# A change to a kernel

A Trainium2 kernel in raw Bass. Each change is traced through the code before it is run; then its result is given, and at the end why.

## The inputs

From the reference program:

~~~python
D_MODEL = 1024
BATCH = 1
SEQ = 512
DEPTH = 2
DEC_BATCH = 1
DEC_SEQ = 512
PAST_LEN = 128
GRID_W = 64
EPS = 1e-6
MLA_HEADS = 8
QK_NOPE = 64
QK_ROPE = 32
V_DIM = 64
Q_LORA = 256
KV_LORA = 256
ROPE_THETA = 10000.0
ATTN_BLOCK = 128
MLA_WIDTH = MLA_HEADS * V_DIM
NA_HEADS = 8
NA_DIM = 64
NA_WIN_H = 8
NA_WIN_W = 16
NA_WIDTH = NA_HEADS * NA_DIM
MIX0_WIDTH = MLA_WIDTH + NA_WIDTH
IN0_SIZES = (Q_LORA, KV_LORA, QK_ROPE, NA_WIDTH, NA_WIDTH, NA_WIDTH, MIX0_WIDTH)
IN0_WIDTH = sum(IN0_SIZES)
ML_HEADS = 4
ML_INNER = 2 * D_MODEL
ML_DIM = ML_INNER // ML_HEADS
ML_CONV = 5
QKV_BLOCK = 4
QKV_NB = ML_INNER // QKV_BLOCK
ML_CHUNK = 128
N_EVEN = (DEPTH + 1) // 2
N_ODD = DEPTH // 2
kernel_name = 'hybrid_mla_natten_mlstm_encoder'
~~~

The reference program's inputs, by name, type and shape:

~~~text
x_prompt: float32 [1, 512, 1024]
x_sample: float32 [1, 512, 1024]
c_prompt: float32 [1, 1024]
c_sample: float32 [1, 1024]
g_norm: float32 [2, 1024]
w_ada: float32 [2, 1024, 3072]
b_ada: float32 [2, 3072]
g_final: float32 [1024]
w_in0: float32 [1, 1024, 3104]
g_qlat: float32 [1, 256]
g_kvlat: float32 [1, 256]
w_uq: float32 [1, 256, 768]
w_ukv: float32 [1, 256, 1024]
na_rpb: float32 [1, 8, 15, 31]
w_out0: float32 [1, 1024, 1024]
w_in1: float32 [1, 1024, 4096]
conv_w: float32 [1, 5, 2048]
conv_b: float32 [1, 2048]
w_q: float32 [1, 512, 4, 4]
w_k: float32 [1, 512, 4, 4]
w_v: float32 [1, 512, 4, 4]
w_gate: float32 [1, 6144, 16]
b_gate: float32 [1, 16]
g_mh: float32 [1, 2048]
skip: float32 [1, 2048]
w_out1: float32 [1, 2048, 1024]
~~~

## The kernel

This version passes the check below. Parts that the changes do not touch are left out, as marked.

~~~python
from collections import namedtuple
import concourse.bass as bass
from concourse import mybir
F32 = mybir.dt.float32
F32R = mybir.dt.float32r
ALU = mybir.AluOpType
ACT = mybir.ActivationFunctionType
AX = mybir.AxisListType
P = 128
D = 1024
T = 512
G = 2
DC = D // P
# ... lines 14 to 24 left out
IC = INNER // P
# ... lines 26 to 33 left out
VA = dict(c=(0, 16), gn=(16, 32), bada=(32, 80), gfin=(80, 88), gq=(88, 90), gkv=(90, 92), convb=(92, 108))
# ... lines 35 to 37 left out
for _n, _w in (("ident", P), ("blk", 32), ("ones", P), ("mf", 1), ("mb", 1), ("eps", 1), ("one", 1), ("mhalf", 1), ("pad", 3),
# ... lines 39 to 46 left out
N_ZEARLY = 3
B_ZEARLY, B_XM, B_Z, B_OUT1 = 33, 33 + N_ZEARLY, 49, 65
B_END = 81
SLOTS = 3
PAIRS = 2
PER_GROUP = dict(
    a_act=4, a_dve=4, b_act=10, b_full=13, b_kn=4, b_kn_act=4, b_kpe=1, b_kpes=7, b_qr=4, b_qr_act=4, b_rs=1, b_kt=1, b_t0=2, b_t1=3, b_v=4, b_vf=4, blk_done=81,
    c_exp=24, c_max=24, c_nrm=24, c_pa=24, c_pd=24, c_pv=24, c_ri=24, c_s=24, c_t=48, d_hi=8, d_o=8, d_tmp=8, e_conv=80, e_xc=16,
    e_xm=16, f_colc=2, f_dve=9, f_pe=3, f_row=4, f_sc=4, fin_ms=1, fin_rs=1, fin_y=8, g_Am=8, g_D=56, g_P=32, g_Pn=16,
    g_ab=128, g_ar=16, g_dve=80, g_fac=32, g_hn=16, g_kf=16, g_kh=16, g_kk=16, g_mv=16, g_num=16, g_ph=16, g_pt=16, g_rs=16,
    g_s=16, g_skx=16, g_t=16, g_tr=16, g_u=16, g_v=16, g_vf=16, g_vh=16, g_xh=16, g_xs=16, h_hi=16, h_lo=16, h_scaled=16,
    kr_done=1, lat_ln=2, lat_ms=2, lat_ready=4, lat_rstd=2, lat_sq=4, ln_done=1, ms_full=2, naqk_hi=8, naqk_lo=8, nav_full=4, nav_out=4,
    nx_add=7, nx_ln=1, nx_ms=1, nx_sq=8, rstd_done=2, sg_done=8, sg_in0=64, sg_in1=64, sg_out0=64, sg_out1=64, shl=0,
    sq_added=14, sq_done=16, t2_band=8, t2_in0=48, t2_in1=48, t2_in2=32, t2_out=128, t2_raw0=64, t2_raw1=64, up_hi=8, up_lo=8, u_hi=16, u_lo=16, u_z=16,
# ... lines 61 to 70 stand in the diff
    sg_kept = nc.dram_tensor("sg_kept", (DC, P, T), F32, kind="Internal").ap()
    x_kept = nc.dram_tensor("x_kept", (P, DC * T), F32, kind="Internal").ap()
    t2_masked = nc.dram_tensor("t2_masked", (HEADS, P, T), F32, kind="Internal").ap()
    sems = {}
    def sem(name):
        if name not in sems:
            sems[name] = nc.alloc_semaphore(name)
        return sems[name]
# ... lines 79 to 81 left out
    def take(n, at=None):
# ... lines 83 to 89 left out
    def take_r(name, n, at=None):
# ... lines 91 to 96 left out
    def cst(name, rows=P):
        a, b = CONST[name]
        return const[0:rows, a:b]
    ident = cst("ident")
    vecA, vecB = take(P), take(P)
    mod = take(2 * 24 * G).rearrange("p (l c g) -> p l c g", l=2, g=G)
    scl = take(2 * DC * G).rearrange("p (l c g) -> p l c g", l=2, g=G)
    siluc = take(DC * G)
    bif = take(2)
    shl = take_r("shl", 2 * G * DC).rearrange("p (k s) -> p k s", s=2 * G)
    zb = take(N_ZEARLY * G)
# ... lines 108 to 111 left out
    xT = chunks(take(DC * T), T)
# ... lines 113 to 116 left out
    whi = take_r("w_hi", PAIRS * DC * P).rearrange("p (s k n) -> p s k n", s=PAIRS, k=DC)
    wlo = take_r("w_lo", PAIRS * DC * P).rearrange("p (s k n) -> p s k n", s=PAIRS, k=DC)
# ... lines 119 to 121 left out
    acc = take(T)
    LAYER = free[0]
# ... lines 124 to 181 left out
    y_rstd = take(T, at=V0)
# ... lines 183 to 199 left out
    sq1 = chunks(take(2 * T, at=L1), T)
    u_H = pair("u_h", LAYER, LAYER + IC * T, n=IC)
# ... lines 202 to 221 left out
    PS = [nc.alloc_psum_tensor(f"ps{n}", [P, 2 * T], F32) for n in range(4)]
    def ps(n):
        return PS[n // 2][:, n % 2 * T:n % 2 * T + T]
    def ps2(n):
        return PS[n][:, :]
    def va(name, n=0):
        return vecA[:, VA[name][0] + n:VA[name][0] + n + 1]
# ... lines 229 to 234 stand in the diff
    TURN_BANK = (5, 6, 6)
    MOD_SET = 7
    N_AT = 4
    groups = []
    def ada_part(p, k, q, n):
        col = 2 * DC * p + 4 * q
        l, c = divmod(col, 3 * DC)
# ... lines 242 to 247 left out
    def ada_step(pe, p, k, parts):
        for q in range(4):
            if p:
                pe.wait_ge(sem(f"ada_in{q // 2}"), 16 * (DC * (p - 1) + k + 1))
            last = pe.matmul(ps(ADA_BANK[p])[32 * q:32 * q + G], siluc[:, G * k:G * k + G], parts[q],
# ... lines 253 to 264 left out
    def ada_add(dve, p):
        dve.wait_ge(sem("ada_T"), p + 1)
        lo = VA["bada"][0] + 2 * DC * p
        o = mod.rearrange("p l c g -> p (l c) g")[:, 2 * DC * p:2 * DC * (p + 1)].rearrange("p (q n) g -> p q n g", q=4)
        src = ps(TURN_BANK[p]).rearrange("p (n q r) -> p q n r", n=4, q=4)[:, :, :, 0:G]
        bias = vecA[:, lo:lo + 2 * DC].rearrange("p (q n) -> p q n", q=4).unsqueeze(3).to_broadcast([P, 4, 4, G])
        dve.tensor_tensor(o, src, bias, ALU.add).then_inc(sem("mod_set"), 1)
        if p != 1:
# ... lines 273 to 275 left out
            for g in range(G):
                dve.scalar_tensor_tensor(scl[:, l, :, g], mod[:, l, DC:2 * DC, g], 1.0, vecA[:, at_gn:at_gn + DC], ALU.add, ALU.mult)\
# ... lines 278 to 281 left out
    def p_sync(sp):
# ... lines 283 to 285 left out
        for k in range(DC):
            if k == 1:
                sp.dma_start(xT, xs[0]).then_inc(sem("xT_in"), 16)
# ... lines 289 to 332 left out
    def p_scalar(act):
# ... lines 334 to 342 left out
        for c in range(DC):
            groups[0].act_h(act, 0, 0, h_A, which=(c,))
            if 2 <= c < 2 + IC - F_LATE:
# ... lines 346 to 348 left out
                act.activation(Gt[:, n], b[:, 0:P], ACT.Copy).then_inc(sem("p_kept"), 1)
                act.activation(BDv[:, n], b[:, P:2 * P], ACT.Copy).then_inc(sem("p_kept"), 1)
                act.activation(Weff[:, 2 * n:2 * n + 2, 0:16], b[:, 2 * P:2 * P + 32].rearrange("p (a n) -> p a n", a=2), ACT.Copy)\
                    .then_inc(sem("p_kept"), 1)
    def p_vector(dve):
# ... lines 354 to 359 left out
        def expand(c):
            for w in range(3):
                a = Araw[:, w, c, :].unsqueeze(1).to_broadcast([P, 32, 4])
                dve.tensor_tensor(X[:, w, c, :].rearrange("p (n i) -> p n i", i=4), a, blk, ALU.mult).then_inc(sem("p_X"), 1)
# ... lines 364 to 410 left out
    def group(g):
        def at(name, n):
            return PER_GROUP[name] * g + n
        def wait_split(pe, b):
            pe.wait_ge(sem("w_lo"), at("w_lo", b + 1))
        def act_split(act, b):
# ... lines 417 to 420 left out
            if n >= PAIRS:
                act.wait_ge(sem("blk_done"), n - PAIRS + 1)
            cols = slice(0, ROPE if b == B_KR else P)
            act.activation(whi[:, n % PAIRS, :, cols], wring[:, n % SLOTS, :, cols], ACT.Copy).then_inc(sem("w_hi"), 1)
        def dve_split(dve, b):
# ... lines 426 to 429 left out
            if b == B_KR:
                dve.tensor_tensor(whi[:, n % PAIRS, :, ROPE:2 * ROPE], wring[:, n % SLOTS, :, 0:ROPE],
                                  whi[:, n % PAIRS, :, 0:ROPE].bitcast(F32), ALU.subtract).then_inc(sem("w_lo"), 1)
# ... lines 433 to 435 left out
        def pair_of(b):
            return (B_END * g + b) % PAIRS
        def stream_weights(sp, consumed_to):
            while streamed[0] < min(B_END * g + consumed_to + PAIRS + SLOTS, B_END * G):
# ... lines 440 to 442 left out
                sp.dma_start(wring[:, n % SLOTS], blocks_in[n % B_END].rearrange("p (k n) -> p k n", k=DC)).then_inc(sem(f"w_in{n % SLOTS}"), 16)
                streamed[0] += 1
        def three(pe, o, stationary, moving, first, final):
            pe.matmul(o, stationary[0], moving[0], start=first, stop=False)
            pe.matmul(o, stationary[0], moving[1], start=False, stop=False)
            return pe.matmul(o, stationary[1], moving[0], start=False, stop=final)
        def pool_squares(pool, n, sqb):
            for c in range(DC - 1):
                pool.wait_ge(sem("sq_done"), at("sq_done", DC * (n - 1) + c + 1))
                if c == 0:
                    pool.tensor_copy(acc, sqb[:, 0]).then_inc(sem("sq_added"), 1)
                else:
                    pool.wait_ge(sem("sq_added"), at("sq_added", (DC - 1) * (n - 1) + c))
                    pool.tensor_tensor(acc, acc, sqb[:, c % 2], ALU.add).then_inc(sem("sq_added"), 1)
        def pe_mean_square(pe, n, bank, sqb):
            pe.wait_ge(sem("sq_added"), at("sq_added", (DC - 1) * n))
            pe.matmul(ps(bank), cst("ones"), acc, start=True, stop=False)
            pe.wait_ge(sem("sq_done"), at("sq_done", DC * n))
            pe.matmul(ps(bank), cst("ones"), sqb[:, (DC - 1) % 2], start=False, stop=True).then_inc(sem("ms_full"), 1)
        def dve_h(dve, n, l, h, src, splits={}, which=range(DC + 1)):
            for c in which:
# ... lines 464 to 470 left out
                if c >= 1:
                    k = c - 1
                    dve.wait_ge(sem("h_hi"), at("h_hi", DC * n + k + 1))
                    dve.scalar_tensor_tensor(h[1][:, k], htmp[:, k % 2], mod[:, l, k, g:g + 1], h[0][:, k].bitcast(F32),
                                             ALU.add, ALU.subtract).then_inc(sem("h_lo"), 1)
        def act_h(act, n, l, h, which=range(DC)):
            for c in which:
                act.wait_ge(sem("h_scaled"), at("h_scaled", DC * n + c + 1))
                act.activation(h[0][:, c], htmp[:, c % 2], ACT.Identity, bias=mod[:, l, c, g:g + 1]).then_inc(sem("h_hi"), 1)
        def pe_project_two(pe, b, outs, src, h_use):
            steps = [(e, k) for k in range(DC - 2) for e in range(2)] + [(0, DC - 2), (0, DC - 1), (1, DC - 2), (1, DC - 1)]
            for e, k in steps:
# ... lines 483 to 488 left out
                if k == DC - 1:
                    last.then_inc(sem("blk_done"), 1)
        def pe_project(pe, b, out_ap, src):
# ... lines 492 to 495 left out
            last.then_inc(sem("blk_done"), 1)
        def pe_project_narrow(pe, b, out_ap, src):
            wait_split(pe, b)
            for k in range(DC):
                for n in range(2):
                    last = pe.matmul(out_ap[0:2 * ROPE], whi[:, pair_of(b), k, 0:2 * ROPE], src[n][:, k],
                                     start=(k == 0 and n == 0), stop=(k == DC - 1 and n == 1))
            last.then_inc(sem("blk_done"), 1)
        def n_square(act, src, c):
            if c >= 2:
                act.wait_ge(sem("nx_add"), at("nx_add", c - 1))
            act.activation(nsq[:, c % 2], src[:, c], ACT.Square).then_inc(sem("nx_sq"), 1)
        def n_gpsimd(pool):
            for c in range(DC - 1):
# ... lines 510 to 512 left out
                else:
                    pool.wait_ge(sem("nx_add"), at("nx_add", c))
                    pool.tensor_tensor(nacc, nacc, nsq[:, c % 2], ALU.add).then_inc(sem("nx_add"), 1)
        def n_tensor(pe, bank):
            pe.wait_ge(sem("nx_add"), at("nx_add", DC - 1))
            pe.matmul(ps(bank), cst("ones"), nacc, start=True, stop=False)
            pe.wait_ge(sem("nx_sq"), at("nx_sq", DC))
            pe.matmul(ps(bank), cst("ones"), nsq[:, (DC - 1) % 2], start=False, stop=True).then_inc(sem("nx_ms"), 1)
        def n_rstd(act, bank):
            act.preload_act_table(ACT.Ln)
            act.wait_ge(sem("nx_ms"), at("nx_ms", 1))
            act.activation(rstd, ps(bank), ACT.Ln, bias=cst("eps"), scale=1.0 / D).then_inc(sem("nx_ln"), 1)
            act.wait_ge(sem("nx_ln"), at("nx_ln", 1))
            act.activation(rstd, rstd, ACT.Exp, scale=-0.5).then_inc(sem("rstd_done"), 1)
        def fin_tensor(pe, bank):
            pe.wait_ge(sem("sq_added"), at("sq_added", (DC - 1) * 2))
            pe.matmul(ps(bank), cst("ones"), acc, start=True, stop=False)
            pe.wait_ge(sem("sq_done"), at("sq_done", DC * 2))
            pe.matmul(ps(bank), cst("ones"), sq1[:, (DC - 1) % 2], start=False, stop=True).then_inc(sem("ms_full"), 1)
        def fin_rstd(act, bank):
            act.preload_act_table(ACT.Ln)
            act.wait_ge(sem("ms_full"), at("ms_full", 2))
            act.activation(y_rstd, ps(bank), ACT.Ln, bias=cst("eps"), scale=1.0 / D).then_inc(sem("fin_ms"), 1)
            act.wait_ge(sem("fin_ms"), at("fin_ms", 1))
            act.activation(y_rstd, y_rstd, ACT.Exp, scale=-0.5).then_inc(sem("fin_rs"), 1)
        def fin_scale(dve, j):
            dve.wait_ge(sem("fin_rs"), at("fin_rs", 1))
            dve.wait_ge(sem("x_gfin"), at("x_gfin", j + 1))
            dve.tensor_tensor(xT[:, j], xT[:, j], y_rstd, ALU.mult).then_inc(sem("fin_y"), 1)
# ... lines 542 to 547 stand in the diff
                sp.dma_start(uq, up_q).then_inc(sem("up_in"), 16)
                sp.dma_start(ukv, up_kv).then_inc(sem("up_in"), 16)
            def bias_tables(h):
                if h < HEADS:
                    if h >= 2:
                        sp.wait_ge(sem("t2_band"), at("t2_band", h - 1))
                    src = bass.AP(tensor=rpb_pad.tensor, offset=h * BLK_W * RPB_R * 2 * BLK_W,
# ... lines 555 to 559 left out
            for b in range(B_OUT0):
                if b == 1:
                    if g == 0:
                        sp.wait_ge(sem("p_fold"), IC)
                    else:
                        sp.wait_ge(sem("blk_done"), B_END * g + 1)
# ... lines 566 to 570 left out
                stream_weights(sp, b + 1)
                if g and 5 <= b < 5 + DC:
                    groups[g - 1].fin_out(sp, b - 5)
# ... lines 574 to 581 left out
            stream_weights(sp, B_OUT0)
        def a_gpsimd(pool):
# ... lines 584 to 587 left out
            band = cst("band").rearrange("p (b c) -> p b c", b=2).unsqueeze(2).to_broadcast(parts)
            edge = cst("edge").unsqueeze(2).unsqueeze(3).to_broadcast(parts)
# ... lines 590 to 600 left out
        def a_tensor(pe):
# ... lines 602 to 622 left out
            for b in range(B_OUT0):
                if b == B_NAQK + 4:
                    for n in range(2):
                        if n == 1 and g:
                            pe.wait_ge(sem("fin_ms"), g)
                        pe.wait_ge(sem("lat_sq"), at("lat_sq", 2 * (n + 1)))
                        for c in range(2):
                            last = pe.matmul(ps(5 + n), cst("ones"), lsq[:, 2 * n + c], start=(c == 0), stop=(c == 1))
                        last.then_inc(sem("lat_ms"), 1)
                if b == 0 and g:
                    pe.wait_ge(sem("x_upd"), at("x_upd", -4))
# ... lines 634 to 660 left out
        def a_vector(dve):
            for b in range(B_OUT0):
                if b < B_NAQK and b % 2:
                    dve.wait_ge(sem("blk_done"), at("blk_done", b + 1))
# ... lines 665 to 672 left out
                if B_NAV <= b < B_KR and b % 2:
                    dve.wait_ge(sem("blk_done"), at("blk_done", b + 1))
# ... lines 675 to 704 left out
        def a_scalar(act):
            def nav_evict(c):
                act.wait_ge(sem("nav_full"), at("nav_full", c + 1))
                act.activation(nav[:, :, 2 * c:2 * c + 2], ps(7 if c % 2 else 4).rearrange("p (m h d) -> p m h d", m=TM, h=2),
                               ACT.Copy).then_inc(sem("nav_out"), 1)
            for b in range(B_OUT0):
                if b == 3 and g:
                    groups[g - 1].fin_rstd(act, FIN_BANK)
                if b == B_NAQK + 2:
                    for c in range(4):
                        act.wait_ge(sem("a_dve" if c % 2 else "a_act"), at("a_dve" if c % 2 else "a_act", c // 2 + 1))
                        act.activation(lsq[:, c], lat[:, c], ACT.Square).then_inc(sem("lat_sq"), 1)
                if b == B_NAV:
                    for n in range(2):
                        act.wait_ge(sem("lat_ms"), at("lat_ms", n + 1))
                        act.activation(lnl[:, n], ps(5 + n), ACT.Ln, bias=cst("eps"), scale=1.0 / LAT)\
                            .then_inc(sem("lat_ln"), 1)
                    for n in range(2):
                        act.wait_ge(sem("lat_ln"), at("lat_ln", n + 1))
                        act.activation(lrs[:, n], lnl[:, n], ACT.Exp, scale=-0.5).then_inc(sem("lat_rstd"), 1)
                if b < B_NAQK and b % 2 == 0:
                    act.wait_ge(sem("blk_done"), at("blk_done", b + 1))
                    act.activation(lat[:, b], ps(b % 4), ACT.Copy).then_inc(sem("a_act"), 1)
                if B_NAQK <= b < B_NAV:
                    n = b - B_NAQK
                    act.wait_ge(sem("blk_done"), at("blk_done", b + 1))
# ... lines 731 to 734 left out
                    else:
                        act.activation(nak[0][:, n - 4], ps(b % 4), ACT.Copy).then_inc(sem("naqk_hi"), 1)
                if B_NAV <= b < B_KR and b % 2 == 0:
                    act.wait_ge(sem("blk_done"), at("blk_done", b + 1))
                    act.activation(by_block(navT[:, (b - B_NAV) % 2]), in_blocks(ps(b % 4)), ACT.Copy).then_inc(sem("a_act"), 1)
                if b == B_KR:
                    act.wait_ge(sem("blk_done"), at("blk_done", b + 1))
                    act.activation(kr[0:2 * ROPE], ps(b % 4)[0:2 * ROPE], ACT.Copy).then_inc(sem("kr_done"), 1)
                if b >= B_GATE:
                    c = b - B_GATE
                    act.wait_ge(sem("blk_done"), at("blk_done", b + 1))
                    if c == 0 and g:
                        act.wait_ge(sem("fin_y"), DC * g)
# ... lines 748 to 753 left out
                if B_GATE <= b < B_GATE + 4:
                    if b == B_GATE:
                        act.wait_ge(sem("up_in"), at("up_in", 32))
                        if g:
                            act.wait_ge(sem("y_out"), 16 * DC * g)
# ... lines 759 to 761 left out
                    for n in (b - B_GATE, b - B_GATE + 4):
                        act.activation(up_pieces[n][1], up_pieces[n][0], ACT.Copy).then_inc(sem("up_hi"), 1)
# ... lines 764 to 767 left out
        def b_scalar(act):
            for n in range(2):
                act.wait_ge(sem("b_full"), at("b_full", J_QPE + n + 1))
                act.activation(qpe[:, n], b_bank(J_QPE + n), ACT.Copy, scale=QS).then_inc(sem("b_act"), 1)
# ... lines 772 to 777 left out
            for h in range(4, HEADS):
                lo = 32 * (h % 4)
                act.activation(qcat[64:96, h], t0[lo:lo + 32, 1], ACT.Copy).then_inc(sem("b_qr_act"), 1)
            for p in range(2, 4):
                act.wait_ge(sem("b_full"), at("b_full", J_KN + p + 1))
                for e in range(2):
                    act.activation(kcat[0:64, 2 * p + e], b_bank(J_KN + p)[64 * e:64 * e + 64], ACT.Copy).then_inc(sem("b_kn_act"), 1)
            if g == 0:
                act.wait_ge(sem("mod_set"), MOD_SET)
                act.activation(shl[:, :, 0:G], mod[:, 1, 0:DC, :], ACT.Copy).then_inc(sem("shl"), 1)
        def b_vector(dve):
# ... lines 789 to 794 left out
            dve.tensor_tensor(t0[0:ROPE, 2], b_bank(J_KR)[ROPE:2 * ROPE], cst("cos")[ROPE:2 * ROPE], ALU.mult).then_inc(sem("b_kt"), 1)
            dve.tensor_tensor(t1[0:ROPE, 2], b_bank(J_KR)[0:ROPE], cst("sin", ROPE), ALU.mult).then_inc(sem("b_t1"), 1)
            dve.wait_ge(sem("b_t1"), at("b_t1", 1))
            dve.wait_ge(sem("b_kt"), at("b_kt", 1))
            dve.tensor_tensor(kcat[64:96, 0], t0[0:32, 2], t1[0:32, 2], ALU.add).then_inc(sem("b_kpe"), 1)
            for k in range(2):
                dve.wait_ge(sem("b_full"), at("b_full", J_QR + k + 1))
                dve.tensor_tensor(t1[:, k], b_bank(J_QR + k), cst("sin"), ALU.mult).then_inc(sem("b_t1"), 1)
                dve.wait_ge(sem("b_t1"), at("b_t1", 2 + k))
                dve.wait_ge(sem("b_t0"), at("b_t0", 1 + k))
                if k:
                    dve.tensor_tensor(t0[:, 1], t0[:, 1], t1[:, 1], ALU.add).then_inc(sem("b_rs"), 1)
                else:
                    for h in range(4):
                        lo = 32 * h
                        dve.tensor_tensor(qcat[64:96, h], t0[lo:lo + 32, 0], t1[lo:lo + 32, 0], ALU.add).then_inc(sem("b_qr"), 1)
# ... lines 811 to 815 left out
        def b_gpsimd(pool):
            for n in range(2):
                pool.wait_ge(sem(f"sg_out{n}"), at(f"sg_out{n}", 16 * (DC // 2)))
            for k in range(2):
                pool.wait_ge(sem("b_act"), at("b_act", k + 1))
                pool.tensor_tensor(t0[:, k], qpe[:, k], cst("cos"), ALU.mult).then_inc(sem("b_t0"), 1)
# ... lines 822 to 854 left out
        def attention_pair(j):
            if j >= MLA_END:
                return HEADS + j - MLA_END, 0
            quad, e = divmod(j, 2)
# ... lines 859 to 865 left out
        def c_sync(sp):
            def bias(h):
# ... lines 868 to 890 left out
        def c_tensor(pe):
# ... lines 892 to 901 left out
            def score_pair(j):
                u, half = attention_pair(j)
# ... lines 904 to 922 left out
            def score_quad(j):
                u, half = attention_pair(j)
# ... lines 925 to 953 left out
            def values_of_two(j):
                u, half = attention_pair(j)
# ... lines 956 to 1011 left out
        def c_vector(dve):
# ... lines 1013 to 1015 left out
            for i in range(HALVES + 7):
# ... lines 1017 to 1023 left out
                if i < HALVES:
                    u, half = attention_pair(i)
# ... lines 1026 to 1101 left out
                    pe.wait_ge(sem("x_upd"), at("x_upd", j - 3))
# ... lines 1103 to 1107 left out
                last.then_inc(sem("blk_done"), 1)
# ... lines 1109 to 1112 left out
                pe.wait_ge(sem("x_upd"), at("x_upd", 5 + Z_BANK[c]))
                if c == 0 and g == 0:
                    pe.wait_ge(sem("x_upd"), at("x_upd", 7))
# ... lines 1116 to 1126 left out
                last.then_inc(sem("blk_done"), 1)
# ... lines 1128 to 1132 left out
                dve.wait_ge(sem("blk_done"), at("blk_done", B_OUT0 + j + 1))
# ... lines 1134 to 1136 left out
                    .then_inc(sem("x_upd"), 1)
# ... lines 1138 to 1147 left out
                act.wait_ge(sem("x_upd"), at("x_upd", j + 1))
                act.activation(y_E[0][:, j], xT[:, j], ACT.Copy, scale=scl[:, 1, j, g:g + 1]).then_inc(sem("y_hi"), 1)
                if j >= 2:
                    act.wait_ge(sem("sq_added"), at("sq_added", j - 1))
                act.activation(sq[:, j % 2], xT[:, j], ACT.Square).then_inc(sem("sq_done"), 1)
# ... lines 1153 to 1155 left out
            sp.wait_ge(sem("x_upd"), at("x_upd", DC))
# ... lines 1157 to 1172 left out
        def pe_first_two(pe):
            for e, part in ((0, range(6)), (1, range(4)), (0, (6, 7)), (1, range(4, DC))):
# ... lines 1175 to 1180 left out
                if k == DC - 1:
                    last.then_inc(sem("blk_done"), 1)
        def act_up(act):
            act.preload_act_table(ACT.Ln)
            act.wait_ge(sem("ms_full"), at("ms_full", 1))
            act.activation(rstd, ps(MS_BANK), ACT.Ln, bias=cst("eps"), scale=1.0 / D).then_inc(sem("ln_done"), 1)
            act.wait_ge(sem("ln_done"), at("ln_done", 1))
            act.activation(rstd, rstd, ACT.Exp, scale=-0.5).then_inc(sem("rstd_done"), 1)
            def early_silu(c):
                act.wait_ge(sem("z_norm"), at("z_norm", c + 1))
                act.activation(sz[:, c % 2], sz[:, c % 2], ACT.Silu, bias=zb[:, G * c + g:G * c + g + 1]).then_inc(sem("z_sg"), 1)
# ... lines 1192 to 1200 left out
            for c in range(IC):
                act.wait_ge(sem("blk_done"), at("blk_done", B_XM + c + 1))
                act.activation(xm[:, c], up_bank(c), ACT.Copy).then_inc(sem("e_xm"), 1)
# ... lines 1204 to 1208 left out
        def act_silu(act, c):
            act.wait_ge(sem("e_conv"), at("e_conv", TAPS * (c + 1)))
            act.activation(xc[:, c], yconv[:, c % 2], ACT.Silu, bias=va("convb", c)).then_inc(sem("e_xc"), 1)
        def dve_up(dve):
# ... lines 1213 to 1215 left out
            if g == 0:
                dve.wait_ge(sem("blk_done"), at("blk_done", B_XM))
                parts = ps(BIAS_BANK)[:, 0:2 * N_ZEARLY * G].rearrange("p (e s r) -> p e r s", s=2, r=G)
                dve.tensor_reduce(zb.rearrange("p (e r) -> p e r", r=G), parts, AX.X, ALU.add).then_inc(sem("z_bias"), 1)
            def early_z(c):
                dve.wait_ge(sem("blk_done"), at("blk_done", B_ZEARLY + c + 1))
                if c >= 2:
                    dve.wait_ge(sem(f"z_out{c % 2}"), at(f"z_out{c % 2}", 16 * (c // 2)))
                dve.tensor_tensor(sz[:, c % 2], ps(Z_BANK[c]), rstd, ALU.mult).then_inc(sem("z_norm"), 1)
            for c in range(2):
                early_z(c)
            for c in range(IC):
# ... lines 1228 to 1234 left out
                dve.tensor_scalar(y, src, vb("convw", 2 * IC + c), None, ALU.mult).then_inc(sem("e_conv"), 1)
                for n, t in enumerate((0, 1, 3, 4)):
# ... lines 1237 to 1239 left out
                    dve.scalar_tensor_tensor(y[:, lo:hi], src[:, lo + d:hi + d], vb("convw", t * IC + c),
                                             y[:, lo:hi], ALU.mult, ALU.add).then_inc(sem("e_conv"), 1)
# ... lines 1242 to 1253 left out
        def pe_gate_sum(pe):
            pe.wait_ge(sem("f_sc"), at("f_sc", 1))
            pe.matmul(ps(GATE_BANK)[0:40], cst("sel"), gate_part, start=True, stop=True).then_inc(sem("f_pe"), 1)
# ... lines 1257 to 1260 left out
        def e_sync(sp):
# ... lines 1262 to 1308 left out
            sp.dma_start(xT.rearrange("p c w -> p (c w)"), x_kept).then_inc(sem("x_back"), 16)
            z_back(3, (2, 3))
            stream_weights(sp, B_END)
        def e_gpsimd(pool):
# ... lines 1313 to 1329 left out
            def norm_factors(h, m):
                n = 4 * h + m
                pool.wait_ge(sem("g_mv"), at("g_mv", n + 1))
                pool.tensor_scalar(hln[:, m:m + 1], mv[:, m, 1:2], cst("eps"), None, ALU.add).then_inc(sem("g_fac"), 1)
                pool.wait_ge(sem("g_fac"), at("g_fac", 2 * n + 1))
                pool.tensor_tensor(hrs[:, m:m + 1], hln[:, m:m + 1], cst("mhalf"), ALU.pow).then_inc(sem("g_fac"), 1)
# ... lines 1336 to 1338 left out
            def times_z(h):
                for c in range(HC):
# ... lines 1341 to 1343 left out
                    pool.tensor_tensor(xc[:, n], xc[:, n], sz[:, n % 2], ALU.mult).then_inc(sem("u_z"), 1)
# ... lines 1345 to 1373 left out
        def e_tensor(pe):
# ... lines 1375 to 1409 left out
            def scores(h, part):
                pe.wait_ge(sem("g_xs"), at("g_xs", 4 * h + 4))
                for i in part:
                    if h > 0:
                        pe.wait_ge(sem("g_P"), at("g_P", 8 * (h - 1) + 2 * (i + 1)))
                    for c in range(HC):
                        if i == 0:
                            pe.wait_ge(sem("g_kk"), at("g_kk", 4 * h + c + 1))
                        last = three(pe, ps(i), (xcs[0][:, c, i * P:(i + 1) * P], xcs[1][:, c, i * P:(i + 1) * P]),
# ... lines 1419 to 1438 left out
            def values(h):
                pe.wait_ge(sem("g_v"), at("g_v", 4 * h + 4))
                for m in range(TM):
                    for s in range(TM):
                        if m == 0:
                            pe.wait_ge(sem("g_pt"), at("g_pt", 4 * h + s + 1))
                        last = three(pe, ps(4 + m), (pts[0][:, s, m * P:(m + 1) * P], pts[1][:, s, m * P:(m + 1) * P]),
                                     (Vs[0][:, s], Vs[1][:, s]), s == 0, s == TM - 1)
                    last.then_inc(sem("g_num"), 1)
            def back(h):
                pe.wait_ge(sem("g_hn"), at("g_hn", 4 * h + 4))
                for c in range(HC):
                    if h + 1 < ML_H:
                        pe.wait_ge(sem("g_v"), at("g_v", 4 * (h + 1) + c + 1))
                    for m in range(TM):
# ... lines 1454 to 1461 stand in the diff
                    pe.wait_ge(sem("g_u"), at("g_u", IC))
                wait_split(pe, b)
                for k in range(DC):
                    c = half * DC + k
                    pe.wait_ge(sem("u_lo"), at("u_lo", c + 1))
                    last = three(pe, ps(j), (whi[:, pair_of(b), k], wlo[:, pair_of(b), k]),
                                 (u_H[0][:, c], u_H[1][:, c]), c == 0, c == IC - 1)
                last.then_inc(sem("blk_done"), 1)
# ... lines 1470 to 1502 left out
            for b in range(B_TAIL + 1, B_END):
                if b == B_TAIL + N_AT + 2 and g + 1 < G:
                    groups[g + 1].n_tensor(pe, 7)
                if b == B_TAIL + 8 and g + 1 < G:
                    pe.wait_ge(sem("nx_ln"), g + 1)
                out1(b)
        def e_scalar(act):
            def hi_keys(h):
                for c in range(HC):
# ... lines 1512 to 1516 left out
                    act.activation(kks[0][:, c], ps(c + (4 if h else 0)), ACT.Copy).then_inc(sem("g_kh"), 1)
            def hi_values(h):
                for i, n in enumerate(V_ORDER[h]):
                    act.wait_ge(sem("g_vf"), at("g_vf", 4 * h + i + 1))
                    act.activation(Vs[0][:, n], ps(4 + n), ACT.Copy).then_inc(sem("g_vh"), 1)
            def decay(h, i):
# ... lines 1523 to 1528 left out
                for d in range(2):
# ... lines 1530 to 1534 left out
                    if hi > lo:
                        act.activation(sl[:, lo:hi], Abc[:, d, lo:hi], ACT.Exp, bias=a).then_inc(sem("g_D"), 1)
            def normalise(h, m):
                act.wait_ge(sem("g_rs"), at("g_rs", 4 * h + m + 1))
                act.activation(xm[:, h * HC + m], ps(4 + m), ACT.Identity, bias=hrs[:, 4 + m:5 + m],
                               scale=hrs[:, m:m + 1]).then_inc(sem("g_hn"), 1)
            def hi_u(h, part=range(HC)):
                act.wait_ge(sem("g_tr"), at("g_tr", 4 * h + 4))
                for c in part:
                    n = h * HC + c
                    act.wait_ge(sem("u_z"), at("u_z", n + 1))
                    act.activation(u_H[0][:, n], xc[:, n], ACT.Copy).then_inc(sem("u_hi"), 1)
# ... lines 1547 to 1550 left out
            for c in range(N_ZEARLY, IC):
                if c == N_ZEARLY:
                    act_silu(act, IC - 1)
                if c == F_PART:
                    act.wait_ge(sem("f_pe"), at("f_pe", 1))
                    act.activation(gate_part, ps(GATE_BANK), ACT.Copy).then_inc(sem("f_sc"), 1)
                act.wait_ge(sem("blk_done"), at("blk_done", B_Z + c + 1))
# ... lines 1558 to 1562 left out
                if c == F_PART + 1:
                    act.wait_ge(sem("f_row"), at("f_row", 1))
                    act.activation(gE, gE, ACT.Exp, scale=-1.0).then_inc(sem("f_sc"), 1)
                    act.wait_ge(sem("f_sc"), at("f_sc", 2))
                    act.activation(gE, gE, ACT.Ln, bias=cst("one", 8)).then_inc(sem("f_sc"), 1)
                if c == F_PART + 1:
                    hi_keys(0)
                if c == F_A + 1:
                    act.wait_ge(sem("f_row"), at("f_row", 4))
                    act.activation(gE, gE, ACT.Exp, scale=-1.0).then_inc(sem("f_sc"), 1)
# ... lines 1573 to 1580 left out
            for h in range(ML_H):
# ... lines 1582 to 1584 left out
                for s in range(TM):
                    act.wait_ge(sem("g_t"), at("g_t", 4 * h + s + 1))
                    act.activation(pts[0][:, s], ps(4 + s), ACT.Copy).then_inc(sem("g_ph"), 1)
# ... lines 1588 to 1605 left out
            for b in range(B_TAIL + 1, B_END):
                n = b - B_TAIL
                if g + 1 < G and n > N_AT:
                    if n == N_AT + 2:
                        groups[g + 1].n_rstd(act, 7)
                    if N_AT + 3 <= n < N_AT + 3 + DC:
                        groups[g + 1].act_h(act, 0, 0, h_A, (n - N_AT - 3,))
                act_split(act, b + PAIRS)
                if n == 1:
                    hi_u(ML_H - 1, (2, 3))
                if g + 1 < G and n <= N_AT:
                    if n == 1:
                        act.wait_ge(sem("xn_in"), 16 * (g + 1))
# ... lines 1619 to 1625 stand in the diff
                    act.activation(sq1[:, j % 2], xT[:, j], ACT.Square).then_inc(sem("sq_done"), 1)
                    act.wait_ge(sem("sq_done"), at("sq_done", DC + j + 1))
                    act.activation(xT[:, j], xT[:, j], ACT.Copy, scale=va("gfin", j)).then_inc(sem("x_gfin"), 1)
        def e_vector(dve):
            dves, gates = [0], [0]
            def link(ins):
                dves[0] += 1
# ... lines 1633 to 1638 left out
            def blend(o, fwd, bwd):
                chain(dve.tensor_scalar(o, fwd, cst("mf", 8), None, ALU.mult))
                chain(dve.scalar_tensor_tensor(o, bwd, cst("mb", 8), o, ALU.mult, ALU.add))
            def gate_rows():
                dve.memset(gOnes, 1.0)
                dve.wait_ge(sem("f_pe"), at("f_pe", 2))
                chain(dve.tensor_scalar(gF, ps(GATE_BANK)[32:40], bif[0:8, 1:2], None, ALU.add))
                dve.scalar_tensor_tensor(gE, gF, -1.0, gF, ALU.mult, ALU.max).then_inc(sem("f_row"), 1)
                dve.tensor_scalar(gI, ps(GATE_BANK)[0:8], bif[0:8, 0:1], None, ALU.add).then_inc(sem("f_row"), 1)
            def forget_sums():
                dve.wait_ge(sem("f_sc"), at("f_sc", 3))
                chain(dve.scalar_tensor_tensor(gF, gF, 0.0, gE, ALU.min, ALU.subtract))
                dve.tensor_tensor_scan(gB, gOnes, gF, 0.0, ALU.mult, ALU.add)
                chain(dve.tensor_tensor_scan(gR[:, ::-1], gOnes, gF[:, ::-1], 0.0, ALU.mult, ALU.add))
                blend(gB, gB, gR)
            def running_maxima():
# ... lines 1655 to 1657 left out
                dve.tensor_tensor_scan(gI, gOnes, gA, 0.0, ALU.mult, ALU.max)
                chain(dve.tensor_tensor_scan(gR[:, ::-1], gOnes, gA[:, ::-1], 0.0, ALU.mult, ALU.max))
                blend(gI, gI, gR)
                dve.tensor_tensor(gE, gB, gI, ALU.add).then_inc(sem("f_row"), 1)
            def gate_columns():
                dve.wait_ge(sem("f_pe"), at("f_pe", 3))
                src = ps(GATE_BANK)[:, 0:64].rearrange("p (m k r) -> p m k r", m=4, k=2)
                dve.tensor_scalar(cols[:, :, 0], src[:, :, 0], -1.0, None, ALU.mult).then_inc(sem("f_colc"), 1)
# ... lines 1666 to 1676 left out
            def weights(h, i):
# ... lines 1678 to 1681 left out
                for d in range(2):
                    lo, hi = reach(d, i)
                    dve.scalar_tensor_tensor(sl[d][:, lo:hi], ps(i)[:, lo:hi], ML_D ** -0.5, sl[d][:, lo:hi],
                                             ALU.mult, ALU.mult, accum_out=den[:, i, d:d + 1]).then_inc(sem("g_P"), 1)
# ... lines 1686 to 1699 left out
                dve.scalar_tensor_tensor(Pn[:, i, lo:hi], sl[1][:, lo:hi], r[:, 1:2], Pn[:, i, lo:hi],
                                         ALU.mult, ALU.add).then_inc(sem("g_Pn"), 1)
# ... lines 1702 to 1778 left out
            lo_u(ML_H - 1, (2, 3))
            dve.wait_ge(sem("x_back"), at("x_back", 16))
            for b in range(B_TAIL + 2, B_END):
                n = b - B_TAIL
                if g + 1 < G and N_AT + 3 <= n < N_AT + 4 + DC:
                    if n == N_AT + 3:
                        dve.wait_ge(sem("rstd_done"), 2 * (g + 1) + 1)
# ... lines 1786 to 1797 stand in the diff
        @block.sync
        def _(sp):
            p_sync(sp)
# ... lines 1801 to 1809 stand in the diff
            for group_ in groups:
                group_.a_gpsimd(pool)
                group_.e_gpsimd(pool)
        @block.tensor
        def _(pe):
            p_tensor(pe)
# ... lines 1816 to 1837 stand in the diff
    def put(name, v, rows=P):
        a, b = CONST[name]
        c[0:rows, a:b] = v
    put("ident", np.eye(P))
    perm = np.zeros((P, P))
    for b in range(0, P, 32):
        for m in range(16):
# ... lines 1845 to 1848 left out
    put("ones", 1.0)
# ... lines 1850 to 1862 left out
    put("eps", EPS)
# ... lines 1864 to 1873 left out
def vectors(a):
# ... lines 1875 to 1881 left out
    for tile, name, key in ((VA, "gn", "g_norm"), (VA, "bada", "b_ada"), (VA, "gfin", "g_final"), (VA, "gq", "g_qlat"),
# ... lines 1883 to 1886 left out
def blocks(w_in0, w_out0, w_in1, w_out1):
# ... lines 1888 to 1891 left out
    for b in range(B_END):
# ... lines 1893 to 1908 left out
        else:
            j, half = out1_block(b)
# ... lines 1911 to 1915 left out
    both = np.concatenate([w[..., a:e].reshape(2, P, -1) for a, e in parts], axis=2)
# ... lines 1917 to 1953 left out
~~~

## The check

Each version is built for the chip and then run in the instruction-level simulator with its race detector on. The run must end, and the outputs must be finite and agree with the reference within bounds. A version can fail by a data race, a semaphore race, a deadlock, NaN or inf, wrong values, a read of memory that it has not written, or a refusal by the build. The simulator fills memory that was never written with NaN and refuses most reads of bytes that still belong to an earlier tile.

## Change 1, to the kernel above

~~~diff
--- before.py
+++ after.py
@@ -61,10 +61,14 @@
     up_in=32, w_lo=81, x_back=16, x_gfin=8, x_out=16, x_upd=16, y_hi=8, y_lo=8, z_bias=0, z_in0=128, z_in1=128, z_norm=3,
     z_out0=128, z_out1=128, z_sg=16)
 Group = namedtuple("Group", "a_sync a_gpsimd a_tensor a_scalar a_vector e_sync e_gpsimd e_tensor e_scalar e_vector act_split dve_split stream_weights"
-                           " dve_h act_h n_square n_gpsimd n_tensor n_rstd fin_tensor fin_rstd fin_scale fin_out")
+                           " dve_h act_h n_square n_gpsimd n_tensor n_rstd fin_tensor fin_rstd fin_scale fin_out last_tensor last_out")
 def out1_block(b):
-    quad, n = divmod(b - B_OUT1, 8)
-    return 4 * quad + n % 4, n // 4
+    n = b - B_OUT1
+    if n < 8:
+        return n % 4, n // 4
+    if n < 14:
+        return 4 + (n - 8) % 3, (n - 8) // 3
+    return DC - 1, n - 14
 def trunk(nc, xs, rows_in, fold_in, w_ada, blocks_in, up_q, up_kv, rpb_pad, const_in, out):
     a_rows = nc.dram_tensor("a_rows", (2 * ML_H, T), F32, kind="Internal").ap()
     z_kept = nc.dram_tensor("z_kept", (IC, P, T), F32, kind="Internal").ap()
@@ -229,6 +233,7 @@
     def vb(name, n=0):
         return vecB[:, VB[name][0] + n:VB[name][0] + n + 1]
     streamed = [0]
+    COL_HALVES = (slice(0, T // 2), slice(T // 2, T))
     ADA_STEPS = 2 * DC
     ADA_AT = {b: s for s, b in enumerate((1, 3, 4, 6, 7, 9, 10, 12, 14, 15, 17, 18, 20, 21, 22, 23))}
     ADA_BANK = (7, 7, 5)
@@ -542,6 +547,36 @@
         def fin_out(eng, j):
             eng.wait_ge(sem("fin_y"), at("fin_y", j + 1))
             eng.dma_start(out[g, j * P:(j + 1) * P, :], xT[:, j]).then_inc(sem("y_out"), 16)
+        def last_tensor(pe, bank, part):
+            t = COL_HALVES[part]
+            pe.wait_ge(sem("sq_added"), at("sq_added", (DC - 1) * 2))
+            pe.matmul(ps(bank)[:, t], cst("ones"), acc[:, t], start=True, stop=False)
+            pe.wait_ge(sem("sq_done"), at("sq_done", DC * 2 + part))
+            pe.matmul(ps(bank)[:, t], cst("ones"), sq1[:, (DC - 1) % 2, t], start=False, stop=True).then_inc(sem("ms_full"), 1)
+        def last_square(act, part):
+            t, j = COL_HALVES[part], DC - 1
+            act.wait_ge(sem("x_upd"), at("x_upd", 2 * DC + part))
+            act.wait_ge(sem("sq_added"), at("sq_added", (DC - 1) + j - 1))
+            act.activation(sq1[:, j % 2, t], xT[:, j, t], ACT.Square).then_inc(sem("sq_done"), 1)
+            act.wait_ge(sem("sq_done"), at("sq_done", 2 * DC + part))
+            act.activation(xT[:, j, t], xT[:, j, t], ACT.Copy, scale=va("gfin", j)).then_inc(sem("x_gfin"), 1)
+        def last_rstd(act, bank, part):
+            t = COL_HALVES[part]
+            act.wait_ge(sem("ms_full"), at("ms_full", 2 + part))
+            act.activation(y_rstd[:, t], ps(bank)[:, t], ACT.Ln, bias=cst("eps"), scale=1.0 / D).then_inc(sem("fin_ms"), 1)
+            act.wait_ge(sem("fin_ms"), at("fin_ms", 1 + part))
+            act.activation(y_rstd[:, t], y_rstd[:, t], ACT.Exp, scale=-0.5).then_inc(sem("fin_rs"), 1)
+        def last_scale(dve, part, js):
+            t = COL_HALVES[part]
+            dve.wait_ge(sem("fin_rs"), at("fin_rs", 1 + part))
+            for j in js:
+                dve.wait_ge(sem("x_gfin"), at("x_gfin", j + 1 + (part if j == DC - 1 else 0)))
+                dve.tensor_tensor(xT[:, j, t], xT[:, j, t], y_rstd[:, t], ALU.mult).then_inc(sem("fin_y"), 1)
+        def last_out(sp):
+            for part, t in enumerate(COL_HALVES):
+                for j in range(DC):
+                    sp.wait_ge(sem("fin_y"), at("fin_y", DC * part + j + 1))
+                    sp.dma_start(out[g, j * P:(j + 1) * P, t], xT[:, j, t]).then_inc(sem("y_out"), 16)
         FIN_BANK = 6
         def a_sync(sp):
             def latent_weights():
@@ -1454,8 +1489,22 @@
                         last = pe.transpose(ps(4 + c)[:, m * P:(m + 1) * P],
                                             xm[:, h * HC + m, c * P:(c + 1) * P], ident)
                     last.then_inc(sem("g_tr"), 1)
+            def last_columns(pe, part):
+                t = COL_HALVES[part]
+                for c in range(IC):
+                    b = B_END - 2 + c // DC
+                    if part == 0 and c % DC == 0:
+                        wait_split(pe, b)
+                    last = three(pe, ps(DC - 1)[:, t], (whi[:, pair_of(b), c % DC], wlo[:, pair_of(b), c % DC]),
+                                 (u_H[0][:, c, t], u_H[1][:, c, t]), c == 0, c == IC - 1)
+                    if part == 1 and c == 5:
+                        last_tensor(pe, FIN_BANK, 0)
+                last.then_inc(sem("blk_done"), 1)
             def out1(b):
                 j, half = out1_block(b)
+                if g == G - 1 and b >= B_END - 2:
+                    last_columns(pe, b - (B_END - 2))
+                    return
                 if j < 4:
                     pe.wait_ge(sem("g_P"), at("g_P", 8 * ML_H))
                 else:
@@ -1619,7 +1668,12 @@
                     for c in range(2 * n - 2, 2 * n):
                         groups[g + 1].n_square(act, x_next, c)
                 j, half = out1_block(b)
-                if half:
+                if g == G - 1 and b >= B_END - 2:
+                    part = b - (B_END - 2)
+                    act.preload_act_table(ACT.Ln)
+                    last_square(act, part)
+                    last_rstd(act, FIN_BANK, part)
+                elif half:
                     act.wait_ge(sem("x_upd"), at("x_upd", DC + j + 1))
                     if j >= 2:
                         act.wait_ge(sem("sq_added"), at("sq_added", (DC - 1) + j - 1))
@@ -1786,12 +1840,23 @@
                     groups[g + 1].dve_h(dve, 0, 0, h_A, x_next, which=(n - N_AT - 3,))
                 dve_split(dve, b + PAIRS)
                 j, half = out1_block(b)
-                if half:
+                if g == G - 1 and b >= B_END - 2:
+                    part = b - (B_END - 2)
+                    t = COL_HALVES[part]
+                    if part:
+                        last_scale(dve, 0, range(4))
+                    dve.wait_ge(sem("blk_done"), at("blk_done", b + 1))
+                    dve.scalar_tensor_tensor(xT[:, j, t], ps(j)[:, t], mod[:, 1, 16 + j, g:g + 1], xT[:, j, t], ALU.mult, ALU.add)\
+                        .then_inc(sem("x_upd"), 1)
+                    if part:
+                        last_scale(dve, 0, range(4, DC))
+                        last_scale(dve, 1, range(DC))
+                elif half:
                     dve.wait_ge(sem("blk_done"), at("blk_done", b + 1))
                     dve.scalar_tensor_tensor(xT[:, j], ps(j), mod[:, 1, 16 + j, g:g + 1], xT[:, j],
                                              ALU.mult, ALU.add).then_inc(sem("x_upd"), 1)
         return Group(a_sync, a_gpsimd, a_tensor, a_scalar, a_vector, e_sync, e_gpsimd, e_tensor, e_scalar, e_vector, act_split, dve_split,
-                     stream_weights, dve_h, act_h, n_square, n_gpsimd, n_tensor, n_rstd, fin_tensor, fin_rstd, fin_scale, fin_out)
+                     stream_weights, dve_h, act_h, n_square, n_gpsimd, n_tensor, n_rstd, fin_tensor, fin_rstd, fin_scale, fin_out, last_tensor, last_out)
     groups.extend(group(g) for g in range(G))
     LAST = groups[G - 1]
     with nc.Block() as block:
@@ -1801,9 +1866,8 @@
             for group_ in groups:
                 group_.a_sync(sp)
                 group_.e_sync(sp)
-            for j in range(DC):
-                LAST.fin_out(sp, j)
-            sp.wait_ge(sem("y_out"), 16 * DC * G)
+            LAST.last_out(sp)
+            sp.wait_ge(sem("y_out"), 16 * DC * (G + 1))
         @block.gpsimd
         def _(pool):
             groups[0].n_gpsimd(pool)
@@ -1816,22 +1880,19 @@
             for group_ in groups:
                 group_.a_tensor(pe)
                 group_.e_tensor(pe)
-            LAST.fin_tensor(pe, 6)
+            LAST.last_tensor(pe, 6, 1)
         @block.scalar
         def _(act):
             p_scalar(act)
             for group_ in groups:
                 group_.a_scalar(act)
                 group_.e_scalar(act)
-            LAST.fin_rstd(act, 6)
         @block.vector
         def _(dve):
             p_vector(dve)
             for group_ in groups:
                 group_.a_vector(dve)
                 group_.e_vector(dve)
-            for j in range(DC):
-                LAST.fin_scale(dve, j)
 def constants():
     import numpy as np
     c = np.zeros((P, CONST_W), np.float32)
~~~

### Trace

1. The hunks in order.
- `out1_block` is renumbered. Offsets 0..7 keep j = n%4. Offsets 8..13 give j = 4,5,6 twice. Offsets 14 and 15 give j = 7, halves 0 and 1. `Group` gains two fields.
- `COL_HALVES` gives columns 0:256 and 256:512.
- New `last_tensor`, `last_square`, `last_rstd`, `last_scale`, `last_out` touch `acc`, `sq1`, `xT`, `y_rstd`, bank 6, and sq_added, sq_done, x_upd, x_gfin, ms_full, fin_ms, fin_rs, fin_y, y_out.
- `last_columns` on TensorE touches bank 7, `whi`, `wlo`, `u_H`, blk_done. `out1` sends blocks 79 and 80 of the last group to it.
- The ScalarE and VectorE tails of blocks 79 and 80 are replaced for the last group.
- The main program replaces the old final calls.

2. Does the renumbering feed the right weights? `blocks` also calls `out1_block(b)`, so packing follows the new order. The halves of j = 0..3 finish at offsets 4..7, those of j = 4,5,6 at 11,12,13, and j = 7 at 15. x_upd therefore still rises in j order, and `at("x_upd", DC + j + 1)` keeps its meaning in both groups. In group 0, j = 4 starts at offset 8. B_TAIL is not printed, but the unchanged `n` ranges fit B_TAIL = B_OUT1, so the nx_ln wait precedes offset 8 as before. Bank 7 is first reused later than before. This closes.

3. Are the weights for both last blocks available? For g=1, `pair_of(79)` = 160%2 = 0 and `pair_of(80)` = 1, so both sit in the ring together. Part 0 calls `wait_split` at c=0 (b=79) and c=8 (b=80). The ScalarE split of block 80 has n=161 and waits for blk_done 160, which is block 78. It is issued at the loop trip b=78, ahead of that trip's tail. Nothing in it depends on part 0, so no cycle forms. Part 1 rereads the same slots, and no later split overwrites them in the last group. `last_columns` increments blk_done once per part, to 161 and 162, matching `at("blk_done", b + 1)` for b=79 and 80.

4. Are u_H and bank 7 ready without the skipped waits? The u_lo waits up to 16 and the `g_u` wait for IC precede j=4..6 on the same TensorE queue, so both hold by then.

5. Semaphore counts, relative to the start of group 1.
- x_upd is 15 after j=6, then 16 and 17; `last_square` waits 2*8+part = 16, 17.
- sq_done is 15 after j=6, then 16 and 17; `last_tensor` waits 16+part.
- sq_added reaches 14. `last_square` waits 7+6 = 13, which is the add of c=5, the previous user of `sq1[:, 1]`.
- ms_full waits 2 and 3; fin_ms and fin_rs wait 1 and 2.
- x_gfin is 7 after j=6, then 8 and 9; `last_scale` waits j+1, with 8+part for j=7.
- fin_y rises 1..8 for part 0 (0..3, then 4..7) and 9..16 for part 1, as `last_out` waits.
- y_out ends at 16*(8+16) = 384 = 16*DC*(G+1). All close, and each of these semaphores has one incrementing engine, or is y_out, whose only late wait is for the total.

6. Could the tail deadlock? TensorE part 1 stops at c==5 for sq_done 16. ScalarE gives that after x_upd 16, which VectorE gives after blk_done of part 0. ScalarE then waits for ms_full 2 from that same `last_tensor`. VectorE at b=80 waits for fin_rs 1, then for blk_done 162, which TensorE reaches after c=15. ScalarE part 1 waits for x_upd 17. The chain ends with `LAST.last_tensor(pe, 6, 1)`. No cycle.

7. Bank 6: `last_tensor` part 0 starts there with start=True while j=6 was read by VectorE. sq_done 16 follows x_upd 16, which follows the j=6 read on VectorE's FIFO. Part 1 of `last_tensor` waits for sq_done 17, which ScalarE issues after the part 0 Exp, itself after fin_ms of the Ln that reads bank 6. ScalarE's read and TensorE's next write of bank 6 are therefore ordered.

8. Is bank 7 ordered likewise? Part 0 ends with
`last.then_inc(sem("blk_done"), 1)`
and VectorE, on blk_done 161, runs `dve.scalar_tensor_tensor(xT[:, j, t], ps(j)[:, t], ...)` with j=7, columns 0:256, all 128 partitions. On TensorE, block 80 calls `last_columns(pe, 1)`. The `wait_split` is guarded by `part == 0`, so the first matmul into `ps(7)[:, 256:512]` has no wait. Three matmuls for each of c=0..5, eighteen in all, are issued before `last_tensor` waits for sq_done 16. Only that wait implies x_upd 16, the end of VectorE's read.

9. Do disjoint columns rescue it? `ps(7)` is one 2 KiB bank: `PS[3]` holds two banks and `ps(7)` its second 512 fp32 columns. The Trainium skill's PSUM page states that a TensorE write and a VectorE read of one bank and 32-partition quadrant at the same time raise PSUM_COLLISION, disjoint columns included, and that guarding goes by bank and quadrant, not by address. Both accesses span all four quadrants. The start=True of part 1 clears bits, not the finished data in 0:256, so values alone would survive. The accesses themselves are unordered, and part 1 follows part 0 back to back, so overlap is the normal schedule.

10. Remaining places. `y_rstd` at V0 is written after ms_full 2, hence after TensorE's reads of the values region. ScalarE's in-place Copy of `xT[:, 7, t]` waits for its own square. VectorE's two halves of `xT` and the DMA reads cover disjoint columns ordered by fin_y. `preload_act_table` precedes Square and Copy, which the skill's ScalarE page does not place set by set beyond calling copy filler in every set; the compiled load covers it. Operands are legal: fp32 PSUM, fp32 or float32r SBUF, 256 columns.

11. Weighing: counts, ring slots and ordering close everywhere except bank 7 between the two column halves, where eighteen TensorE writes run beside VectorE's read with no wait. That meets the check on every normal schedule, provided the detector judges by bank. If it judges by byte, the version would probably pass. The forecast is a PSUM bank conflict.

Verdict before the run: it fails with a data race (chance of passing: 33 in 100).

### Result

The version failed with a data race.

~~~text
PsumBankConflict: PSUM bank conflict (core 0): DVE READ(ps3) and the earlier PE WRITE(ps3) both use PSUM bank 7, partitions 0-31, and nothing orders them: the earlier instruction is PE instruction #6485 and engine DVE is only synchronized with PE instructions through #6467.
Prior Instruction I-9728 :  PE Matmult out=[dt.float32@ps3_set+768:[[1024, 128], [1, 256]]] in=[dt.float32r@u_h_hi_138_set+2816:[[8192, 128], [1, 256]], dt.float32r@w_lo_65_set+640:[[2048, 128], [1, 128]]] start_tensor_calc=False stop_tensor_calc=False tile_size=(128, 128) tile_position=(0, 0) 
Current Instruction I-14676 : DVE TensorScalarPtr wait:S[blk_done]>=161 out=[dt.float32@at_7416_4096_61_set+3584:[[4096, 128], [1, 256]]] in=[dt.float32@ps3_set+512:[[1024, 128], [1, 256]], dt.float32@at_2104_96_52_set+95:[[96, 128], [1, 1]], dt.float32@at_7416_4096_61_set+3584:[[4096, 128], [1, 256]]] op0=AluOpType.mult reverse0=False op1=AluOpType.add reverse1=False apply_transpose=False is_tensor_scalar_addr=False is_scalar_tensor_tensor=True is_tensor_tensor_scan=False negate_second_output=False  update:S[x_upd]++1
~~~

## Trying a fix

Step 8 found it: PE #6485 is the eighteenth part 1 matmul (c=5, `ps3`+768), after #6467, covered by blk_done 161; DVE reads `ps3`+512. Part 1 must wait for x_upd 16. Similarly, `last_tensor` part 1 first writes bank 6 before its sq_done wait, unordered with ScalarE's Ln.

~~~diff
--- before.py
+++ after.py
@@ -550,4 +550,6 @@
         def last_tensor(pe, bank, part):
             t = COL_HALVES[part]
+            if part:
+                pe.wait_ge(sem("fin_ms"), at("fin_ms", part))
             pe.wait_ge(sem("sq_added"), at("sq_added", (DC - 1) * 2))
             pe.matmul(ps(bank)[:, t], cst("ones"), acc[:, t], start=True, stop=False)
@@ -1492,4 +1494,6 @@
             def last_columns(pe, part):
                 t = COL_HALVES[part]
+                if part:
+                    pe.wait_ge(sem("x_upd"), at("x_upd", 2 * DC))
                 for c in range(IC):
                     b = B_END - 2 + c // DC
~~~

Waiting for x_upd 16 puts part 1 after VectorE's read of bank 7; that read needs only blk_done 161, so no cycle forms. Waiting for the first fin_ms of the last group puts the second sum after the Ln read of bank 6, and ScalarE reaches that Ln through ms_full 2, already issued at c=5. No count changes. The remaining risk is where `y_rstd` lies at V0, because it is now written while `u_H` is still read. Chance of passing: 84 in 100.

The patched version passed the check.

The pass confirms that the two waits suffice together; no run tested the `fin_ms` wait alone, and the patched version was not run on a chip. It cures the fault. The `x_upd` wait gives up the overlap of VectorE's bank 7 read with part 1's matmuls. The squares and reciprocal root of part 0, and its scaling of j = 0..3, may still overlap them. The forecast's doubt about V0 rested on left-out lines.

## Why change 1 failed

The Trainium skill's PSUM page gives the rule for both banks: two engines on one bank and quadrant must be ordered, even at disjoint columns. Before the change nothing was written to bank 7 after the last group's j=7 sum, and `fin_tensor` summed the squares into bank 6 once, so neither VectorE's read nor ScalarE's Ln had a later TensorE write beside it.

A chip is harmed if the accesses overlap, which back-to-back issue makes likely for bank 7: the skill reports `PSUM_COLLISION` and mostly wrong data for the reader. Not run on a chip.

The trace in hindsight. The forecast of the trace was right; step 8 decided it.

Step 7 is false where it orders bank 6 by "Part 1 of `last_tensor` waits for sq_done 17". The `acc` matmul with start=True comes before that wait, behind only sq_added 14, already met. ScalarE's Ln read of bank 6 columns 0:256 was therefore unordered with it, a second bank conflict that no run shows. The `fin_ms` wait removes it in the patched version.

Step 7 also orders part 0's first write by "sq_done 16"; it is sq_added 14, through sq_done 15 and x_upd 15.

Step 11 is false: "ordering close everywhere except bank 7"; bank 6 was open too.

B_TAIL in step 2 and the V0 reads in step 10 rested on left-out lines. The result settles the bank-or-byte doubt: by bank.

To carry over. When one PSUM result is split into column halves so that evacuation overlaps the next half's matmuls, check that the halves lie in different banks or that a wait stands between the read and the next write. For the first matmul into a bank that another engine may still be reading, also check which waits stand before it, not merely inside the same helper.
